# Hybrid MLA and forgetting-attention block with gated branches and output projection

A Trainium2 kernel in Tile, and a series of changes to it. Each change is traced through the code, then its result is given.

The kernel normalizes and transposes the tokens, then runs sixteen attention stages that alternate the fox branch (`br == 1`) and the MLA branch (`br == 0`) over eight head pairs, and ends in a merge that gates both branches and multiplies by `w_out`. While one stage's attention runs, its `fill` list interleaves the projections of the next stage, with the tensor engine held in program order by `manual_schedule`. Weights arrive by `wload` into raw tiles that rotate over the tags `wraw`, `wraw2` and `wb` (those of `q_mla` go to `wm`, and those of the `later` gates in the merge to `spare_room`), and are then split into high and low parts in tiles of tag `w` or `wb`. Fox, gate and z weights are `Halved`: a peak per weight goes into a lane of an `sc` tile, and one small matmul in `run_` turns the lanes into power-of-two scales. Tile orders conflicting accesses to a tile, and a raw slot returns only after the last read of the raw tile.

## The inputs

The reference program's inputs, by name, type and shape:

~~~text
x: float32 [1, 512, 1024]
meta_tokens: float32 [16, 1024]
pre_norm_g: float32 [1, 1024]
w_in: float32 [1, 1024, 7600]
fox_forget_b: float32 [1, 16]
mla_q_norm_g: float32 [1, 256]
mla_kv_norm_g: float32 [1, 128]
w_uq: float32 [1, 256, 1536]
w_ukv: float32 [1, 128, 2048]
w_br_mla: float32 [1, 1024, 1024]
w_br_fox: float32 [1, 1024, 1024]
w_out: float32 [1, 1024, 1024]
post_norm_g: float32 [1, 1024]
~~~

## The kernel

This version passes the check below. Parts that the changes do not touch are left out, as marked.

~~~python
import math
from contextlib import ExitStack, nullcontext
import numpy as np
import concourse.bass as bass
import concourse.tile as tile
from concourse import mybir
from concourse.masks import make_identity
from concourse._compat import with_exitstack
F32 = mybir.dt.float32
F32R = mybir.dt.float32r
F16 = mybir.dt.float16
BF16 = mybir.dt.bfloat16
I32 = mybir.dt.int32
AF = mybir.ActivationFunctionType
ALU = mybir.AluOpType
AX = mybir.AxisListType
PSUM = bass.MemoryType.PSUM
DRAM = bass.MemoryType.DRAM
D = 1024
S = 512
META = 16
L = S + META
NH = 16
KD = D // 128
EPS = 1e-6
R_Q = 256
R_KV = 128
NOPE = 64
ROPE = 32
HD = 64
THETA = 10000.0
O_CQ, O_ZM, O_FQ, O_FK, O_FV, O_F, O_ZF, O_GA, O_GB = 0, 416, 1440, 2464, 3488, 4512, 4528, 5552, 6576
NSM = R_Q + R_KV + ROPE + NH
SC_MLA = 1.0 / math.sqrt(NOPE + ROPE)
SC_FOX = 4.0 / math.sqrt(HD)
NEG = -1.0e30
PSCALE = 512.0
GRP = ((0, 1, 2), (3,))
SF_STEP = 272
PN_STEP = 5
HALF = 272
CUT = 240
ROW = 16
ROW16 = 16
def f32(ap):
    return ap.bitcast(F32)
@with_exitstack
def block_kernel(ctx: ExitStack, tc: tile.TileContext, x, meta_tokens, pre_norm_g, w_in, fox_forget_b,
# ... lines 49 to 55 left out
    wbr = [w_br_mla[0].rearrange("(k p) f -> p k f", p=128), w_br_fox[0].rearrange("(k p) f -> p k f", p=128)]
    wuq = w_uq[0].rearrange("(k p) f -> p k f", p=128)
    wukv = w_ukv[0]
    const = ctx.enter_context(tc.tile_pool(name="const", bufs=1))
    dram = ctx.enter_context(tc.tile_pool(name="dram", bufs=1, space=DRAM))
    ident = const.tile([128, 128], F32, tag="ident", name="ident")
    make_identity(nc, ident)
    eps_t = const.tile([128, 32], F32, tag="eps", name="eps_t")
    nc.gpsimd.memset(eps_t[:, 0:1], EPS)
    nc.gpsimd.memset(eps_t[:, 1:2], 4.0 * EPS)
    uTh, uTl = [const.tile([128, KD, L], F32R, tag=f"token{n}", name=n) for n in ("uTh", "uTl")]
    hTh, hTl = (const.tile([128, KD, ROW16 + L - META], F16, tag=f"token{n}", name=n)[:, :, ROW16 - META :] for n in ("hTh", "hTl"))
    spread = const.tile([128, 128], BF16, tag="spread", name="spread")
    nc.gpsimd.memset(spread, 2.0 ** -14)
    su = const.tile([128, 16], F32, tag="su", name="su")
    padp = ctx.enter_context(tc.tile_pool(name="padp", bufs=1, side="right"))
    pad = padp.tile([128, 40], F32, tag="pad", name="pad")
    c_dram = dram.tile([NH, L], F32, tag="cdram", name="c_dram")
    qpe_dram = dram.tile([NH, 2, 2, 16, S], F32, tag="qpedram", name="qpe_dram")
    wp = ctx.enter_context(tc.tile_pool(name="wp", bufs=3))
    UP = 16
    uid = [0]
    written, sums_out = [False], []
    behind, lead, exps, held, first, halved, lowered = [], [], [], [], [], {}, {}
    def dma(out, src, start=None):
        with tc.issue_after(sums_out[0]) if written[0] and sums_out else nullcontext():
            ins = (start or nc.sync.dma_start)(out=out, in_=src)
        if written[0]:
            tc.keep_in_program_order(ins)
        return ins.ins
    def mm(*a, **k):
        nc.tensor.matmul(*a, **k)
    def tps(*a):
        nc.tensor.transpose(*a)
    def split_lo(eng, lo, src, hi):
        return eng.tensor_tensor(out=lo, in0=src, in1=f32(hi), op=ALU.subtract)
    loads, more = [0], [None]
    def mla_room():
        return more[0].tile([128, 640], F32, tag="wm", name=f"wraw{uid[0]}", bufs=1)
    def wload(srcs, room=None):
        uid[0] += 1
        u = uid[0]
        loads[0] += room is None
        if room is not None:
            raw = room()
        elif more[0] is not None and loads[0] % 7 > 4:
            raw = more[0].tile([128, 1024], F32, tag="wraw2", name=f"wraw{u}")
        elif cycle[0] and loads[0] % cycle[0] < 2:
            raw = f32(wp.tile([128, 1088], F32R, tag="wb", name=f"wraw{u}", bufs=2)[:, 0:1024])
        else:
            raw = wp.tile([128, 1024], F32, tag="wraw", name=f"wraw{u}")
        n = 0
        parts = []
        for src in srcs:
            dims = src.shape[1:]
            w = int(np.prod(dims))
            names = "abcd"[: len(dims)]
            pat = f"p ({' '.join(names)}) -> p {' '.join(names)}"
            rv = raw[:, n : n + w].rearrange(pat, **{c: d for c, d in zip(names, dims)})
            dma(rv, src)
            parts.append((n, w))
            n += w
        return u, raw, parts, n
    low, rooms, cycle = [nc.gpsimd], [0], [5]
    def room_of(u, up=0):
        rooms[0] += 1
        tag, n = ("wb", 2) if rooms[0] % 3 == 0 else ("w", 4)
        return [wp.tile([128, 1088], F32R, tag=tag, name=f"{a}{u}", bufs=n)[:, up : up + 1024] for a in ("w", "wl")]
    def half_rooms(u):
        w = wp.tile([128, 1088], F32R, tag="w", name=f"w{u}", bufs=4)
        return w[:, 0:512], w[:, 512:1024]
    def wsplit(ld, up=0):
        u, raw, parts, n = ld
        if n > 512:
            wh, wl = room_of(u, up)
        else:
            wh, wl = half_rooms(u)
        with tc.issue_after(behind[0]) if behind else nullcontext(), tc.high_priority(offset=first[0]) if first else nullcontext():
            nc.scalar.copy(wh[:, :n], raw[:, :n])
        with tc.issue_after(held[0]) if held else nullcontext():
            split_lo(low[0], wl[:, :n], raw[:, :n], wh[:, :n])
        return [(wh[:, o : o + w], wl[:, o : o + w]) for o, w in parts]
    def wunit(srcs):
        return wsplit(wload(srcs))
    def weights(srcs, wrap, up=0):
        st = {}
        def load():
            if "l" not in st:
                st["l"] = wload(srcs())
        def get():
            load()
            return wrap(wsplit(st["l"], up))
        get.load = load
        return get
    scp = ctx.enter_context(tc.tile_pool(name="scp", bufs=6))
    scale_bank, on, junk = [None], [nc.vector], []
    def scales(ws):
        st = {}
        def peak(j):
            raw = ws[j].load()[1]
            if "sc" not in st:
                st["sc"] = scp.tile([128, 16], F32, tag="sc", name=f"sc{ws[0].src and uid[0]}")
            mp = st["sc"][:, 0:2].bitcast(BF16)[:, j : j + 1]
            if on[0] is nc.scalar:
                with nc.allow_low_precision("a bound that becomes a power of two"):
                    tc.keep_in_program_order(nc.scalar.activation(junk[0], raw, AF.Abs, accum_out=mp))
            else:
                tc.keep_in_program_order(nc.vector.tensor_reduce(out=mp, in_=raw, op=ALU.max, axis=AX.X, apply_absolute_value=True))
        def run_():
            if "done" in st:
                return
            st["done"] = True
            for w in ws:
                w.peak()
            sc, n = st["sc"], len(ws)
            ps = scale_bank[0](f"scale{uid[0]}")[:, 0:n]
            mm(ps, spread, sc[:, 0:2].bitcast(BF16)[:, 0:n], start=True, stop=True)
            t, inv, r = (sc[:, o : o + n] for o in (3, 7, 11))
            with tc.high_priority(offset=200):
                nc.vector.tensor_scalar(out=t.bitcast(I32), in0=ps.bitcast(I32), scalar1=0x7F800000, scalar2=0x00800000,
                                        op0=ALU.bitwise_and, op1=ALU.bitwise_or)
                nc.vector.reciprocal(inv, t)
                nc.gpsimd.tensor_scalar(out=r, in0=t, scalar1=su[:, 5:6], scalar2=1.0, op0=ALU.mult, op1=ALU.mult)
            for j, w in enumerate(ws):
                w.s, w.r = inv[:, j : j + 1], r[:, j : j + 1]
        for j, w in enumerate(ws):
            w.scale, w.at = run_, j
            w.lift = lambda j=j: peak(j)
    class Halved:
        def __init__(self, src, room=None):
            self.src, self.room, self.ld, self.seen, self.scale, self.made = src, room, None, False, None, None
        def load(self):
            if self.ld is None:
                self.ld = wload([self.src()], self.room)
            return self.ld
        def peak(self):
            if not self.seen:
                self.seen = True
                self.lift()
        def __call__(self):
# ... lines 196 to 201 left out
            room = wp.tile([128, 1088], F32R, tag="w", name=f"w{u}", bufs=4)
# ... lines 203 to 213 left out
    def by_k(part, nk):
        h, l = (t.rearrange("p (k f) -> p k f", k=nk) for t in part)
        return (lambda k: h[:, k, :]), (lambda k: l[:, k, :])
    def passes(ps, wh, wl, ah, al, nk, sl):
        n = 0
        for k in range(nk):
            for w, a in ((wh, ah), (wh, al), (wl, ah)):
                mm(ps, w(k), a(k)[:, sl], start=(n == 0), stop=(n == 3 * nk - 1))
                n += 1
    thp = ctx.enter_context(tc.tile_pool(name="thp", bufs=5, side="right"))
    cctx = ExitStack()
    cqk = cctx.enter_context(tc.tile_pool(name="cqk", bufs=1))
    cTh, cTl = (cqk.tile([128, 3, ROW + L - META], F32R, tag=n, name=n)[:, :, ROW - META :] for n in ("cTh", "cTl"))
    accp = ctx.enter_context(tc.tile_pool(name="accp", bufs=3, space=PSUM))
    def acc(name):
        return accp.tile([128, 512], F32, tag="acc", name=name)
    ths = {}
    def unit(name, getw, act, nk, sls, done, banks=None):
        st = {}
        out = []
        def prep():
            if "w" not in st:
                st["w"] = getw()
            return True
# ... lines 238 to 261 left out
    REAL = [slice(META, L)]
    ALLT = [slice(0, HALF), slice(HALF, L)]
    def u_act(k):
        return hTh[:, k, :], hTl[:, k, :]
    def cq_act(k):
        return cTh[:, k, :], cTl[:, k, :]
    def ckv_act(k):
        return cTh[:, 2, :], cTl[:, 2, :]
    def win_w(off, i, room=None):
        return Halved(lambda: win[:, :, off + 128 * i : off + 128 * i + 128], room)
    def run(steps):
        for _, fn in steps:
            fn()
    fctx = ExitStack()
    hlp = fctx.enter_context(tc.tile_pool(name="hlp", bufs=2))
    fx = fctx.enter_context(tc.tile_pool(name="fx", bufs=1))
    KP = [fx.tile([128, L], F32R, tag=n, name=n) for n in ("KPH", "KPL")]
    nc.vector.memset(f32(KP[1]), 0.0)
    hls = {}
    def hl_done(key, n, w, getw=None):
        def done(i, ps):
            if i == 0:
                hls[key] = hlp.tile([128, 2, n], F32R, tag=f"hl{key[0]}", name="hl" + "".join(map(str, key)))
# ... lines 285 to 294 left out
    def q_fox(pr):
        w = win_w(O_FQ, pr)
        return unit(f"fq{pr}", w, u_act, KD, REAL, hl_done(("q", 1, pr), S, S, w))
    def k_fox(pr):
        w = win_w(O_FK, pr)
        return unit(f"fk{pr}", w, u_act, KD, ALLT, hl_done(("k", 1, pr), L, HALF, w), keybank[0])
    lctx = ExitStack()
    with ExitStack() as ph:
        pa = ph.enter_context(tc.tile_pool(name="pa", bufs=2))
        pa1 = ph.enter_context(tc.tile_pool(name="pa1", bufs=1))
        pal = lctx.enter_context(tc.tile_pool(name="pal", bufs=1, side="right"))
        ppt = ph.enter_context(tc.tile_pool(name="ppt", bufs=2, space=PSUM))
        pps = ph.enter_context(tc.tile_pool(name="pps", bufs=2, space=PSUM, side="right"))
        warm = pa1.tile([1, 16], F32, tag="warm", name="warm")
# ... lines 309 to 311 left out
        def load_h(t):
            pool, tag = (wp, "wraw") if t < 3 else (pa, "ht")
            hts[t] = pool.tile([128, D], F32, tag=tag, name=f"ht{t}")
# ... lines 315 to 322 left out
        g8 = pa1.tile([KD, 128], F32, tag="g8", name="g8")
        nc.sync.dma_start(g8, pre_norm_g[0].rearrange("(k p) -> k p", p=128))
        gcol = pa1.tile([128, KD], F32, tag="gcol", name="gcol")
        load_h(1)
        wsh = pa1.tile([128, KD, NSM], F32R, tag="wsh", name="wsh")
        wsl = pa1.tile([128, KD, NSM], F32R, tag="wsl", name="wsl")
        wsr = []
        nsm0 = NSM - NH
        for c in range(4):
            r = pa.tile([128, 2, NSM], F32, tag="wsr", name=f"wsr{c}", bufs=4)
# ... lines 333 to 335 left out
        def small_hi(c, copy):
            return copy(wsh[:, 2 * c : 2 * c + 2, :], wsr[c])
        def small_lo(c, eng):
            cs = slice(2 * c, 2 * c + 2)
            return eng.tensor_tensor(out=wsl[:, cs, :], in0=wsr[c], in1=f32(wsh[:, cs, :]), op=ALU.subtract)
        for t in (2, 4, 3):
            load_h(t)
        gq = pa1.tile([128, R_Q + R_KV], F32, tag="gq", name="gq")
        nc.sync.dma_start(gq[:, 0:R_Q], mla_q_norm_g[0:1].broadcast_to([128, R_Q]))
        nc.sync.dma_start(gq[:, R_Q:], mla_kv_norm_g[0:1].broadcast_to([128, R_KV]))
        rt = pa1.tile([128, 5, 4, 16], F32, tag="rt", name="rt")
        nc.sync.dma_start(rt, rope_tok)
        fb = pa1.tile([NH, 1], F32, tag="fb", name="fb")
        nc.sync.dma_start(fb, fox_forget_b.rearrange("a h -> h a"))
        fa = pal.tile([NH, 3, L], F32, tag="fa", name="fa")
        nc.gpsimd.memset(fa[:, 2], 0.0)
        fT = thp.tile([128, L], F32, tag="th", name="fT")[0:NH]
        def rstd(dst, ss, n, epsc, rows, pin=lambda ins: ins):
            pin(nc.scalar.activation(dst, ss, AF.Sqrt, bias=eps_t[:rows, epsc : epsc + 1], scale=1.0 / n))
            pin(nc.vector.reciprocal(dst, dst))
        nc.vector.tensor_reduce(out=su[0:KD, 8:9].bitcast(BF16)[:, 0:1], in_=g8, op=ALU.max, axis=AX.X, apply_absolute_value=True)
        hns, sts, pts0, squared = {}, {}, {}, {}
        def squares(t, pin):
            rows = 128 if t < 4 else META
            ht = hts[t]
            hn = hns[t] = pa.tile([128, D], F32, tag="hn", name=f"hn{t}", bufs=3)
            st1 = sts[t] = pa.tile([128, 16], F32, tag="st1", name=f"st1_{t}")
# ... lines 363 to 372 left out
        def scaled(t, pin):
            rows = 128 if t < 4 else META
            for sl in halves if t == 0 else [slice(0, D)]:
                pin(nc.vector.tensor_scalar(out=hns[t][:rows, sl], in0=hts[t][:rows, sl], scalar1=sts[t][:rows, 1:2],
                                            scalar2=None, op0=ALU.mult))
        def turn(t, which=range(2)):
            rows = 128 if t < 4 else META
            for half in which:
                pt = acc(f"pt{t}_{half}").rearrange("p (a b) -> p a b", a=4) if t in (1, 4) else \
                    ppt.tile([128, 4, 128], F32, tag="pt", name=f"pt{t}_{half}")
# ... lines 383 to 396 left out
        def turned_all(t):
            rows, d0 = (128, META + 128 * t) if t < 4 else (META, 0)
            for half in range(2):
                um = pa.tile([128, 4, 16], F32, tag="um", name=f"um{t}_{half}")
# ... lines 401 to 407 left out
        def widened(t, half, lo):
            ks, ts = slice(4 * half, 4 * half + 4), slice(META + 128 * t, META + 128 * t + 128)
            if lo:
                nc.gpsimd.tensor_copy(hTl[:, ks, ts], f32(uTl[:, ks, ts]))
            else:
                nc.gpsimd.tensor_copy(uTh[:, ks, ts], hTh[:, ks, ts])
        def narrowed(t):
            ts = slice(META + 128 * t, META + 128 * t + 128)
            rest = pa.tile([128, D], F32, tag="hn", name=f"rest{t}", bufs=3).rearrange("p (k s) -> p k s", k=KD)
# ... lines 417 to 420 left out
        def small(t, which, ks=range(KD)):
            d0, q0 = (META + 128 * t, 0) if t < 4 else (0, R_Q)
            if t not in psms:
                psms[t] = acc("psm4") if t == 4 else pps.tile([128, 512], F32, tag="psm", name=f"psm{t}")
# ... lines 425 to 431 left out
        def back(t):
            rows, d0, q0 = (128, META + 128 * t, 0) if t < 4 else (META, 0, R_Q)
            psm = psms[t]
            sm = pa.tile([128, NSM], F32, tag="sm", name=f"sm{t}")
            st2 = pa.tile([128, 16], F32, tag="st2", name=f"st2_{t}")
# ... lines 437 to 441 left out
            tm = [pa.tile([128, 2, 16], F32, tag="tm", name=f"tm{t}"), psm[:, NSM : NSM + 32].rearrange("p (c f) -> p c f", c=2)]
# ... lines 443 to 454 left out
        def latent(t, sm):
            rows, d0, q0 = (128, META + 128 * t, 0) if t < 4 else (META, 0, R_Q)
            k0 = R_Q + R_KV
            pc = pps.tile([128, 4, 128], F32, tag="pc", name=f"pc{t}", bufs=1)
# ... lines 459 to 476 left out
        gps = ppt.tile([128, 4, 128], F32, tag="pt", name="gps")
# ... lines 478 to 549 left out
        scale_bank[0] = lambda name: ppt.tile([128, 4, 128], F32, tag="pt", name=name)[:, 0]
# ... lines 551 to 586 left out
        nc.sync.dma_start(c_dram, fa[:, 0])
    scale_bank[0] = acc
    PAIRED = [i + 4 * j for i in range(4) for j in range(2)]
    gates = [(i, br) for br in (1, 0) for i in PAIRED]
    thx = [None]
    def gate_unit(room=None, w=None):
        i, br = gates.pop(0)
        w = w or win_w((O_GA, O_GB)[br], i, room)
        def done(_, ps):
            if len(ths) % 7 > 4:
                ths[i, br] = thx[0].tile([128, S], F32, tag="thx", name=f"th{i}{br}")
            else:
                ths[i, br] = thp.tile([128, L], F32, tag="th", name=f"th{i}{br}")[:, 0:S]
            nc.scalar.activation(ths[i, br], ps, AF.Tanh, scale=w.r)
        return unit(f"pg{i}{br}", w, u_act, KD, REAL, done)
    with ExitStack() as att:
        att.enter_context(tc.manual_schedule(engines={mybir.EngineType.PE}))
        ac = att.enter_context(tc.tile_pool(name="ac", bufs=1))
        aw = att.enter_context(tc.tile_pool(name="aw", bufs=2))
        cycle[0] = 7
        more[0] = att.enter_context(tc.tile_pool(name="wx", bufs=2))
        stp = att.enter_context(tc.tile_pool(name="stp", bufs=1, space=PSUM))
        ovp = att.enter_context(tc.tile_pool(name="ovp", bufs=1, space=PSUM))
        def bank(tag):
            return lambda name: stp.tile([128, 512], F32, tag=tag, name=name)
        def ov_bank(name):
            return ovp.tile([128, 512], F32, tag="ov", name=name)
        def two(tag):
            return lambda name: bank(tag + name[-1])(name)
        keybank[0] = lambda name: bank("b0")(name) if name[-1] == "0" else acc(name)
        cb = [[thp.tile([128, L], F32, tag="th", name=f"cb{n}{h}") for h in range(2)] for n in "pm"]
        QP = ac.tile([128, S], F32R, tag="QP", name="QP")
        maskt = ac.tile([128, L + 16], BF16, tag="maskt", name="maskt")
        junk.append(ac.tile([128, 1024], BF16, tag="junk", name="junk"))
        on[0] = nc.scalar
        nc.gpsimd.memset(maskt, 0.0)
        nc.gpsimd.affine_select(out=maskt[:, 400:L], in_=maskt[:, 400:L], pattern=[[-1, 128]], base=0,
                                channel_multiplier=1, compare_op=ALU.is_ge, fill=NEG)
        pn = [ac.tile([128, n, 2, 128], F16, tag=f"pn{g}", name=f"pn{g}") for g, n in enumerate((17, 9))]
        ptt = ac.tile([128, 18, 512], F16, tag="pt", name="pt")
        pts = [ptt.rearrange("p (t h) c -> p h t c", h=2)[:, h] for h in range(2)]
        vh = ac.tile([128, 9, 128], F16, tag="vh", name="vh")
        vps = [ac.tile([128, 9, 128], F16, tag=f"vp{s}", name=f"vp{s}") for s in range(2)]
# ... lines 630 to 633 left out
        masks, normed, whole = [], [], []
        wuqh = wuq.rearrange("p k (h e) -> p k h e", e=NOPE + ROPE)
        def load_qp(pr):
            dma(f32(QP), qpe_dram[2 * pr : 2 * pr + 2].rearrange("h i x f s -> (h i x f) s"))
        def q_mla(pr):
            ld = []
            def load():
                if not ld:
                    ld.append(wload([wuq[:, :, 192 * pr : 192 * pr + 192], wukv[:, 256 * pr : 256 * pr + 256]], mla_room))
            def get():
                load()
                u, raw, _, _ = ld[0]
                wh, wl = half_rooms(u)
                cuts = [(raw[:, 0:384].rearrange("p (b e) -> p b e", e=96)[:, :, 0:NOPE], lambda t: t[:, 0:256].rearrange("p (b e) -> p b e", e=NOPE)),
                        (raw[:, 384:640].rearrange("p (h a e) -> p a h e", h=2, a=2), lambda t: t[:, 256:512].rearrange("p (a h e) -> p a h e", a=2, h=2))]
                for src, to in cuts:
                    with tc.issue_after(behind[0]) if behind else nullcontext():
                        nc.scalar.copy(to(wh), src)
                for src, to in cuts:
                    split_lo(nc.gpsimd, to(wl), src, to(wh))
                w = mw[pr] = [(wh[:, o : o + 128], wl[:, o : o + 128]) for o in range(0, 512, 128)]
                return (lambda k: w[k][0]), (lambda k: w[k][1])
            get.load = load
            halves = hl_done(("q", 0, pr), S, S)
            def q_done(i, ps):
                halves(i, ps)
                if pr:
                    load_qp(pr)
            return unit(f"mq{pr}", get, cq_act, 2, REAL, q_done)
        def pe_unit(g):
            def room():
                if g == 0:
                    return [ptt[:, 8 * n : 8 * n + 8].rearrange("p a b -> p (a b)").bitcast(F32).rearrange("p (c s) -> p c s", c=4)
                            for n in range(2)]
                return gT[0][:, 4:8], gT[1][:, 4:8]
            def results(x):
                if g == 0:
                    return gT[x][:, 4:6]
                return room()[x][:, 2:4]
            if g == 0:
                nc.sync.dma_start(room()[0][:, 0:2], rope_pe)
            out = []
            w = {}
            def half(xi, ws=None):
                if ws:
                    w[0] = ws
                return (lambda k: w[0][2 * xi + k][0]), (lambda k: w[0][2 * xi + k][1])
            def srcs():
                if g:
                    tc.keep_in_program_order(nc.sync.dma_start(room()[0][:, 0:2], rope_pe))
                return [wuqh[:, k, 8 * g : 8 * g + 8, NOPE + 16 * x : NOPE + 16 * x + 16]
                        for x in range(2) for k in range(2)]
            for xi in range(2):
                get = (lambda: half(1)) if xi else weights(srcs, lambda ws: half(0, ws))
                def done(i, ps, xi=xi):
                    r0, tt = room()
                    for cs in range(2):
                        nc.vector.tensor_tensor(out=tt[:, 2 * xi + cs], in0=ps, in1=r0[:, cs], op=ALU.mult)
                out += unit(f"ppe{g}{xi}", get, cq_act, 2, REAL, done)
            def rest(x):
                tt, rr = room()[1], results(x)
                with nullcontext() if g else tc.issue_after(masks[0]):
                    nc.gpsimd.tensor_tensor(out=tt[:, x], in0=tt[:, x], in1=tt[:, 3 - x], op=(ALU.subtract, ALU.add)[x])
                hi, lo = rr[:, 0], rr[:, 1]
                nc.gpsimd.tensor_copy(hi.bitcast(F32R), tt[:, x])
                split_lo(nc.gpsimd, lo.bitcast(F32R), tt[:, x], hi)
                if g:
                    store(x, 0, 8)
                else:
                    for h in range(2):
                        for i in range(2):
                            r = 64 * h + 32 * i + 16 * x
                            dma(f32(QP[r : r + 16]), rr[16 * h : 16 * h + 16, i])
            def store(x, a, b):
                for i in range(2):
                    dma(qpe_dram[8 * g + a : 8 * g + b, i, x], results(x)[16 * a : 16 * b, i])
            return out, rest, store
        mw = {}
        def k_mla(pr):
            return unit(f"mk{pr}", lambda: by_k(mw[pr][2], 1), ckv_act, 1, ALLT, hl_done(("k", 0, pr), L, HALF), two("b"))
        vsc = {}
        def v_unit(br, pr):
# ... lines 716 to 721 left out
            def done(i, ps):
                if i == 0:
                    st["sc"] = aw.tile([128, 16], F32, tag="vsc", name=f"vsc{br}{pr}", bufs=4)
# ... lines 725 to 752 left out
            def tr():
                dma(vps[br], vh.rearrange("p t c -> p (t c)"), nc.sync.dma_start_transpose)
            return unit(f"v{br}{pr}", get, act, nk, ALLT, done, two("c")), [(0, tr)]
        sils = {}
        def z_unit(br, pr):
            w = win_w((O_ZM, O_ZF)[br], pr)
            def done(i, pz):
                sil = aw.tile([128, S], F32, tag="sil", name=f"sil{br}{pr}")
# ... lines 761 to 770 left out
        def attention(br, pr):
# ... lines 772 to 774 left out
            q, k = hls["q", br, pr], hls["k", br, pr]
            def sets(h, b, c0, w):
                hs = slice(64 * h, 64 * h + 64)
                qs, ks = slice(128 * b, 128 * b + 128), slice(c0, c0 + w)
# ... lines 779 to 784 left out
            def sf_of(h, b):
                o, n = SF_STEP * (b % 3), 144 + 128 * b
                return sfs[b // 3][:, h, o : o + n]
            last_set = (4, 2)[br]
            def added(h, b, c0, c1):
                if not br:
                    return [(c0, c1, maskt[:, 384 - 128 * b + c0 : 384 - 128 * b + c1])]
                d = META + 128 * b if b else 0
                return [(a, e, cb[n][h][:, a:e]) for n, a, e in ((0, c0, min(c1, d)), (1, max(c0, d), c1)) if a < e]
# ... lines 794 to 805 left out
            def scores():
                for t in ("nb", "su", "ri"):
                    sums[t] = aw.tile([128, 2, 4], F32, tag=t, name=f"{t}{nm_}")
                for g in range(2):
                    sfs[g] = aw.tile([128, 2, (2 * SF_STEP + 400, L)[g]], F32, tag=f"sf{g}", name=f"sf{nm_}{g}", bufs=1)
# ... lines 811 to 834 left out
            def inverse(su, ri):
                nc.vector.scalar_tensor_tensor(out=su, in0=su, scalar=1.0 / PSCALE, in1=su, op0=ALU.mult, op1=ALU.min)
                return nc.vector.reciprocal(ri, su).ins
            def norm(g):
                def fn():
# ... lines 840 to 846 left out
                    mt = aw.tile([128, 2, nb_, META], F32, tag=f"mt{g}", name=f"mt{nm_}{g}", bufs=1)
# ... lines 848 to 861 left out
                    def high(b, h):
                        sf, hi, _, rib = parts(b, h)
                        normed[:] = [nc.scalar.activation(hi, sf, AF.Copy, scale=rib).ins]
                    def lower(b, h):
                        sf, hi, lo, rib = parts(b, h)
                        nc.vector.scalar_tensor_tensor(out=lo, in0=sf, scalar=rib, in1=hi, op0=ALU.mult, op1=ALU.subtract)
# ... lines 868 to 900 left out
        def stores(a, b):
            written[0] = True
            for x in range(2):
                store0(x, a, b)
            written[0] = False
        def bias(pr):
            return [nc.sync.dma_start(cb[0][h], c_dram[2 * pr + h : 2 * pr + h + 1].broadcast_to([128, L])).ins
                    for h in range(2)][1:]
        def masked_bias():
            for h in range(2):
                plain, masked = cb[0][h], cb[1][h]
                with tc.issue_after(lead[0]) if lead else nullcontext():
                    nc.gpsimd.tensor_copy(masked[:, 0:META], plain[:, 0:META])
                    masks[:] = [nc.gpsimd.affine_select(out=masked[:, META:].rearrange("p (b c) -> p b c", c=128),
                                            in_=plain[:, META:].rearrange("p (b c) -> p b c", c=128),
                                            pattern=[[0, 4], [-1, 128]], base=0, channel_multiplier=1,
                                            compare_op=ALU.is_ge, fill=NEG).ins]
        def in_order():
            written[0] = True
        stages = [(br, pr) for pr in range(NH // 2) for br in (1, 0)]
        vts = {}
        def feed(br, pr):
            q = (q_mla, q_fox)[br](pr)
            k = (k_mla, k_fox)[br](pr)
            v, vts[br, pr] = v_unit(br, pr)
            return q, k, v
        def ahead(steps):
            fns = [fn for _, fn in steps if hasattr(fn, "load")]
            for n, fn in enumerate(fns):
                fn.nxt = [f.load for f in fns[n + 1 : n + 4] if not hasattr(f, "halved")]
        v, vts[1, 0] = v_unit(1, 0)
        pe0, rest0, store0 = pe_unit(0)
        pe_rest = [(0, lambda x=x: rest0(x)) for x in range(2)]
        g = gate_unit(w=early[1])
        opening = pe0 + v + [(0, in_order)] + g[:4]
        begun = g[4:]
        zs = {pr: (z_unit(1, pr), z_unit(0, pr)) for pr in range(NH // 2)}
        feeds = {n: feed(*stages[n]) for n in range(1, len(stages))}
        last_gates = [gate_unit() for _ in range(3)]
        tail = gate_unit()
        after = [gate_unit() for _ in range(2)]
        def halves_of(units):
            ws = [u[0][1].halved for u in units]
            scales(ws)
            return ws
        sets = [halves_of(((tail, *after) if n + 1 == len(stages) else zs[pr + 1]) if not br else feeds[n + 2] if n + 2 < len(stages) else last_gates)
                for n, (br, pr) in enumerate(stages)]
        first_z = halves_of(zs[0])
        def call(*fns):
            return [(0, fn) for fn in fns]
        def peaks(ws, engine):
            on[0] = engine
            for w in ws:
                w.peak()
        def after_keys(w, pr):
            behind[:] = [halved[("k", 0, pr), 1]]
            w()
            behind.clear()
        def loads_of(ws):
            return call(*[w.load for w in ws])
        fills, middles = [], []
        for si, (br, pr) in enumerate(stages):
            last = si + 1 == len(stages)
            ws = sets[si]
            if br == 1:
                za, zb = zs[pr]
                q, k, v = feeds[si + 1]
                fill = (vts[br, pr] if pr else begun) + za + q + zb[:3] + k + zb[3:5] + v + call(ws[0]) + zb[5:] + call(lambda ws=ws, p=stages[si + 1]: after_keys(ws[1], p[1]))
                middles.append([])
            else:
                q, k, v = last_gates if last else feeds[si + 1]
                if last:
                    fill = vts[br, pr] + q + k + v[:2] + call(ws[0].scale, ws[0]) + v[2:] + call(ws[1])
                else:
                    fill = vts[br, pr] + q + k[:KD] + v[:4] + call(ws[0].scale, ws[0]) + v[4:8] + call(lambda n=si + 1: peaks(sets[n][2:], nc.vector)) + v[8:] + call(ws[1]) + k[KD:]
                middles.append([sets[si - 1][2]])
            if br and si:
                fill += sum(map(loads_of, sets[si + 2 : si + 3]), [])
            if si == 5:
                pe, rest1, _ = pe_unit(1)
                fill[20:20] = pe
            fills.append(fill)
        ahead(opening + sum(fills, []) + tail)
        for w in first_z:
            w.load()
        run(pe0)
        sums_out[:] = bias(0)
        behind.clear()
        for r in (64, 32, 96):
            nc.sync.dma_start(f32(KP[0][r : r + ROPE]), f32(KP[0][0:ROPE]))
# ... lines 991 to 993 left out
        gT += [const.tile([128, KD, S], F32, tag=f"tokenuT{n}", name=f"gT{i}") for i, n in enumerate("hl")]
        for w in first_z:
            w.peak()
        run(opening[len(pe0) : -4])
        first_z[0].scale()
# ... lines 999 to 1005 left out
        for si, (br, pr) in enumerate(stages):
# ... lines 1007 to 1012 left out
            if si == 0:
                run(fill[:5])
                run(vts[1, 0] + pe_rest)
                n0()
                bias(1)
                low[0] = nc.vector
                for ahead_ in [fn.prep for _, fn in fill[5:] if hasattr(fn, "prep")][:2]:
                    first[:] = [60]
                    with tc.issue_after(whole[0]):
                        ahead_()
                    first.clear()
                low[0] = nc.gpsimd
                n1()
                for w in sets[0]:
                    w.peak()
                run(fill[5:9])
                for w in sets[1] + sets[2]:
                    w.load()
                run(fill[9:])
            else:
                if si == 1:
                    stores(2, 4)
                run(fill[:3])
                if si == 2:
                    stores(4, 8)
                run(fill[3:5])
                if si == 1:
                    behind[:] = exps[:1]
                if si == 2:
                    behind.clear()
                n0()
                if pr and not (br or last):
                    bias(pr + 1)
                if br:
                    sets[si][0].scale()
                for job in middles[si]:
                    job()
                if not br and si > 1:
                    run(loads_of(sets[si]))
                run(fill[5:9])
                run(fill[9:11])
                if br:
                    behind[:] = [halved[("k", 1, pr), 1]]
                run(fill[11:12])
                if br:
                    behind.clear()
                n1()
                if not br:
                    if last:
                        peaks(sets[si][:1], nc.scalar)
                        peaks(sets[si][1:], nc.vector)
                    else:
                        peaks(sets[si], nc.scalar)
                        peaks(sets[si + 1][:2], nc.vector)
                if not (br or last):
                    masked_bias()
                if 6 <= si < 8:
                    written[0] = True
                    rest1(si - 6)
                    written[0] = False
                run(fill[12:])
            written[0] = False
            if si == 1:
                behind[:] = [halved[("k", 1, 1), 0]]
            late = [va]
        run(tail[:4])
        after[1][0][1].halved()
        va()
        run(tail[4:])
    more[0], cycle[0], on[0] = None, 0, nc.vector
    fctx.close()
    cctx.close()
    low[0] = nc.vector
    with ExitStack() as mg:
        mg.enter_context(tc.manual_schedule(engines={mybir.EngineType.PE}))
        m1 = mg.enter_context(tc.tile_pool(name="m1", bufs=1, side="right"))
        mgg = ExitStack()
        m2 = mgg.enter_context(tc.tile_pool(name="m2", bufs=1))
        HK = KD // 2
        gh, gl = (m2.tile([128, KD, S], F32R, tag=n, name=n) for n in ("gh", "gl"))
        thx[0] = mgg.enter_context(tc.tile_pool(name="thx", bufs=2))
        sp = mgg.enter_context(tc.tile_pool(name="sp", bufs=5, space=PSUM))
        tb = [m1.tile([128, HK, 512], F32, tag=f"tb{n}", name=f"tb{n}") for n in range(4)]
        a1 = [m1.tile([128, HK, 256], F32R, tag=n, name=n) for n in ("a1h", "a1l")]
        a2 = [m1.tile([128, HK, S], F32R, tag=n, name=n) for n in ("a2h", "a2l")]
        mx = gT[0]
        sh, sl = [], []
        def spare_room(n, dt):
            return m1.tile([128, 1024], dt, tag=f"room{n}", name=f"room{n}_{uid[0]}")
        def sum_rooms():
            for n in "hl":
                t = const.tile([128, 2, 1024], F32R, tag=f"tokenhT{n}", name=f"sums{n}")
                sh.extend(t[:, j].rearrange("p (k s) -> p k s", k=HK) for j in range(2))
            sl.extend(spare_room(n, F32R).rearrange("p (k s) -> p k s", k=HK) for n in range(4))
        def halved_g(br):
            for k in range(KD):
                nc.scalar.copy(gh[:, k], gT[br][:, k])
                split_lo(nc.vector, gl[:, k], gT[br][:, k], gh[:, k])
        def py(i, br):
            def get():
                return by_k(wunit([wbr[br][:, :, 128 * i : 128 * i + 128]])[0], KD)
            def done(_, ps):
                nc.vector.scalar_tensor_tensor(out=gT[br][:, i], in0=ths[i, br], scalar=1.0, in1=ps, op0=ALU.add, op1=ALU.mult)
# ... lines 1116 to 1122 left out
        def tsum(n, half):
            ks = slice(2 * half, 2 * half + 2)
            t11, t12, t22, t21 = (t[:, ks] for t in tb)
            out, a, b = ((t11, t12, t11), (t12, t22, t12), (t22, t22, t11), (t21, t21, t22))[n]
            nc.vector.tensor_tensor(out=out, in0=a, in1=b, op=ALU.subtract)
# ... lines 1128 to 1138 left out
        def split_to(to, src):
            nc.scalar.copy(to[0], src)
            split_lo(nc.vector, to[1], src, to[0])
# ... lines 1142 to 1144 left out
        def comb(out, p, q, op=ALU.subtract):
            nc.vector.tensor_tensor(out=out, in0=p, in1=q, op=op)
        def pair_py(i, br):
# ... lines 1148 to 1151 left out
            X, Y, Z = (sp.tile([128, 512], F32, tag="s", name=f"{n}{i}{br}")[:, 0:256] for n in "xyz")
# ... lines 1153 to 1155 left out
            def take(src):
# ... lines 1157 to 1162 left out
                return to
            def prod(ps, a, w, first, last):
                q = 0
                for k in range(HK):
# ... lines 1167 to 1170 left out
            def gated(dst, th, ts, ps, add):
                if add:
                    held[:] = [nc.vector.tensor_tensor(out=dst, in0=ps, in1=dst, op=ALU.add).ins]
                return nc.vector.scalar_tensor_tensor(out=dst, in0=th[:, ts], scalar=1.0, in1=dst if add else ps, op0=ALU.add, op1=ALU.mult)
# ... lines 1175 to 1198 left out
            prod(Z, S4, w22, False, True)
            gated(c12, th2, lo_, Z, True)
            held[:] = [read]
            prod(X, A22, t4, False, True)
            closed[i] = gated(c21, th1, up, X, False).ins
        closed = {}
        pairs = [pair_py(i, 1) for i in range(HK)]
        with tc.issue_after(normed[0]):
            split_to(A11, g11)
            split_to(A22, g22)
            comb(g22, g21, g22, ALU.add)
            split_to(S1, g22)
        run(after[0])
        next(pairs[0])
        with tc.issue_after(normed[0]):
            comb(g21, g11, g21)
            comb(g11, g22, g11)
            split_to(S2, g11)
            next(pairs[0])
        run(after[1])
        with tc.issue_after(normed[0]):
            split_to(A12, g12)
            comb(g12, g12, g11)
            split_to(S3, g21)
            split_to(S4, g12)
        def bank_s(name):
            return sp.tile([128, 512], F32, tag="s", name=name)
        scale_bank[0] = bank_s
        later = [gate_unit(lambda n=n: spare_room(n % 4, F32)) for n in range(len(gates))]
        lws = [u[0][1].halved for u in later]
        for n in range(0, len(lws), 2):
            scales(lws[n : n + 2])
        for i in range(HK):
            for w in lws[2 * i : 2 * i + 2]:
                w.peak()
            for at in pairs[i]:
                if at:
                    lws[2 * i].scale()
# ... lines 1237 to 1263 left out
        o1 = mg.enter_context(tc.tile_pool(name="o1", bufs=1))
        op5 = mg.enter_context(tc.tile_pool(name="op5", bufs=5, space=PSUM))
        yo, xr = (o1.tile([128, 4, D], F32, tag=n, name=n) for n in ("yo", "xr"))
        gp = o1.tile([128, D], F32, tag="gp", name="gp")
        ss = pad[:, 16:32].rearrange("p (t n) -> p t n", t=4)
        jk = op5.tile([128, 512], F32, tag="po", name="jk")
# ... lines 1270 to 1273 left out
        def plain(kb, n, c):
            k0 = HK * kb + 2 * c
            return by_k(wunit([wout[:, k0 : k0 + 2, 512 * n : 512 * n + 512]])[0], 2)
        def summed(n, c):
            uid[0] += 1
            raw = tb[n][:, 2 * c : 2 * c + 2].rearrange("p k f -> p (k f)")
            return by_k(wsplit((uid[0], raw, [(0, 1024)], 1024))[0], 2)
# ... lines 1281 to 1286 left out
        pin = tc.keep_in_program_order
        def block(ps, a, t0, w, c, r, first, last, cs=slice(0, 512)):
            q = 0
            for kk in range(2):
                k = 2 * c + kk
                ts = slice(t0 + 128 * r, t0 + 128 * r + 128)
                for x, b in ((a[0], w[0]), (a[1], w[0]), (a[0], w[1])):
                    mm(ps[r][:, cs], x[:, k, ts], b(kk)[:, cs], start=(first and c == 0 and q == 0), stop=(last and c == 1 and q == 5),
                       skip_group_check=True)
                    q += 1
        def product(ps, a, t0, getw, first, last):
            for c in range(2):
                w = getw(c)
                for r in range(2):
                    block(ps, a, t0, w, c, r, first, last)
        def squares_of(src, t, n, w=512):
            nc.scalar.activation(jk[:, :w], src, AF.Square, accum_out=ss[:, t, n : n + 1])
        def first_sum(t, n):
            pin(nc.vector.tensor_scalar(out=ss[:, t, 2:3], in0=ss[:, t, n : n + 1], scalar1=1.0 / D, scalar2=4.0 * EPS,
                                        op0=ALU.mult, op1=ALU.add))
        def scaled_g(t, sl, src=None):
            pin(nc.vector.tensor_tensor(out=yo[:, t, sl], in0=yo[:, t, sl] if src is None else src, in1=gp[:, sl], op=ALU.mult))
        def finish_t(t, n, order):
# ... lines 1310 to 1315 left out
        X, Z = ([op5.tile([128, 512], F32, tag="po", name=f"{n}{r}") for r in range(2)] for n in "xz")
        Y = [acc(f"y{r}") for r in range(2)]
# ... lines 1318 to 1360 left out
_INS = ['x', 'meta_tokens', 'pre_norm_g', 'w_in', 'fox_forget_b', 'mla_q_norm_g', 'mla_kv_norm_g', 'w_uq', 'w_ukv',
        'w_br_mla', 'w_br_fox', 'w_out', 'post_norm_g']
_OUTS = [((1, S, D), 'float32')]
def _rope_tables():
# ... lines 1365 to 1373 left out
    pe = np.stack([np.tile(cos[META:].T, (8, 1)), np.tile(sin[META:].T, (8, 1))], axis=1)
    return {'rope_tok': tok, 'rope_pe': np.ascontiguousarray(pe)}
def kernel(**inputs):
# ... lines 1377 to 1383 left out
    for name in _INS + ['rope_tok', 'rope_pe']:
        a = np.ascontiguousarray(inputs[name] if name in inputs else tables[name])
        arrays[f"in_{name}_dram"] = a
        args.append(nc.dram_tensor(f"in_{name}_dram", a.shape, _mybir.dt.from_np(a.dtype), kind="ExternalInput").ap())
    for i, (shape, dtype) in enumerate(_OUTS):
        dt = _mybir.dt.from_np(np.dtype(dtype))
        args.append(nc.dram_tensor(f"out_{i}_dram", shape, dt, kind="ExternalOutput").ap())
# ... lines 1391 to 1395 left out
~~~

## The check

Each version is built for the chip and then run in the instruction-level simulator with its race detector on. The run must end, and the outputs must be finite and agree with the reference within bounds. A version can fail by a data race (a PSUM bank conflict among them), a semaphore race, a deadlock, NaN or inf, wrong values, a read of memory that it has not written, or a refusal by the build. The simulator fills memory that was never written with NaN and refuses most reads of bytes that still belong to an earlier tile. Tile gives a tile its slot at its first write; tiles of one tag take their slots in the order in which the code first writes them, while other ready work may be reordered; a deadlock over slots is found when the kernel is built.

## Change 1, to the kernel above

~~~diff
--- before.py
+++ after.py
@@ -1033,7 +1033,7 @@
                 if si == 1:
                     stores(2, 4)
                 run(fill[:3])
-                if si == 2:
+                if si == 3:
                     stores(4, 8)
                 run(fill[3:5])
                 if si == 1:
@@ -1043,12 +1043,8 @@
                 n0()
                 if pr and not (br or last):
                     bias(pr + 1)
-                if br:
-                    sets[si][0].scale()
                 for job in middles[si]:
                     job()
-                if not br and si > 1:
-                    run(loads_of(sets[si]))
                 run(fill[5:9])
                 run(fill[9:11])
                 if br:
~~~

The change moves `stores(4, 8)` from the third stage to the fourth and drops the early `scale()` and `loads_of(sets[si])` calls from the stage loop. Two things are to be checked: whether `qpe_dram` holds heads 4 to 7 before `load_qp` reads them, from `gT` bytes still intact, and whether every weight in `sets[si]` is still loaded and scaled before its first use.

`stages` alternates `(1, pr)` and `(0, pr)`, so `load_qp(2)`, called by the `q_done` of `feeds[5]`, runs in the fill of `si == 4`, and `load_qp(3)` in that of `si == 6`. They read heads 4 to 7; heads 2 and 3 still come from `stores(2, 4)` at `si == 1`. The store at `si == 3` stands before both reads, and the dependence through the tile `qpe_dram` makes each load wait for its completion, as the Trainium skill's DMA page requires. Its source `gT[x][:, 4:6]` is reused by `pe_unit(1)`, whose steps enter the fill of `si == 5`, so the bytes are intact.

For odd `si`, the `peaks` calls over `sets[si]` reach `ws[j].load()`. For `si > 1` the load of `sets[si][1]` now comes later, still after `middles`, and the raw seven loads back is split before it; `sets[si][0]` is then, except at `si == 5`, loaded by the first step of `q` through `nxt`, as before the change. `ws[0].scale` follows `vts`, `q`, eight steps of `k` and four of `v`, or two whole gate units in the last stage, hence inside `run(fill[12:])`.

For even `si`, the stage before has peaked all three members. The scale then comes with `call(ws[0])`: the printed `si == 0` branch runs that step on `sets[0]` after peaks alone. Every weight is loaded and scaled before use.

Verdict: it passes the check.

Result: the version passed the check.

## Change 2, on top of change 1

This one passes the check and is taken as given; some later changes start from it.

~~~diff
--- before.py
+++ after.py
@@ -41,7 +41,7 @@
 HALF = 272
 CUT = 240
 ROW = 16
-ROW16 = 16
+ROW16 = 32
 def f32(ap):
     return ap.bitcast(F32)
 @with_exitstack
@@ -90,15 +90,13 @@
     def split_lo(eng, lo, src, hi):
         return eng.tensor_tensor(out=lo, in0=src, in1=f32(hi), op=ALU.subtract)
     loads, more = [0], [None]
-    def mla_room():
-        return more[0].tile([128, 640], F32, tag="wm", name=f"wraw{uid[0]}", bufs=1)
     def wload(srcs, room=None):
         uid[0] += 1
         u = uid[0]
-        loads[0] += room is None
+        loads[0] += 1
         if room is not None:
             raw = room()
-        elif more[0] is not None and loads[0] % 7 > 4:
+        elif more[0] is not None and loads[0] % 8 > 4:
             raw = more[0].tile([128, 1024], F32, tag="wraw2", name=f"wraw{u}")
         elif cycle[0] and loads[0] % cycle[0] < 2:
             raw = f32(wp.tile([128, 1088], F32R, tag="wb", name=f"wraw{u}", bufs=2)[:, 0:1024])
@@ -148,7 +146,7 @@
         get.load = load
         return get
     scp = ctx.enter_context(tc.tile_pool(name="scp", bufs=6))
-    scale_bank, on, junk = [None], [nc.vector], []
+    scale_bank = [None]
     def scales(ws):
         st = {}
         def peak(j):
@@ -156,11 +154,7 @@
             if "sc" not in st:
                 st["sc"] = scp.tile([128, 16], F32, tag="sc", name=f"sc{ws[0].src and uid[0]}")
             mp = st["sc"][:, 0:2].bitcast(BF16)[:, j : j + 1]
-            if on[0] is nc.scalar:
-                with nc.allow_low_precision("a bound that becomes a power of two"):
-                    tc.keep_in_program_order(nc.scalar.activation(junk[0], raw, AF.Abs, accum_out=mp))
-            else:
-                tc.keep_in_program_order(nc.vector.tensor_reduce(out=mp, in_=raw, op=ALU.max, axis=AX.X, apply_absolute_value=True))
+            tc.keep_in_program_order(nc.vector.tensor_reduce(out=mp, in_=raw, op=ALU.max, axis=AX.X, apply_absolute_value=True))
         def run_():
             if "done" in st:
                 return
@@ -603,8 +597,8 @@
         att.enter_context(tc.manual_schedule(engines={mybir.EngineType.PE}))
         ac = att.enter_context(tc.tile_pool(name="ac", bufs=1))
         aw = att.enter_context(tc.tile_pool(name="aw", bufs=2))
-        cycle[0] = 7
-        more[0] = att.enter_context(tc.tile_pool(name="wx", bufs=2))
+        cycle[0] = 8
+        more[0] = att.enter_context(tc.tile_pool(name="wx", bufs=3))
         stp = att.enter_context(tc.tile_pool(name="stp", bufs=1, space=PSUM))
         ovp = att.enter_context(tc.tile_pool(name="ovp", bufs=1, space=PSUM))
         def bank(tag):
@@ -617,8 +611,6 @@
         cb = [[thp.tile([128, L], F32, tag="th", name=f"cb{n}{h}") for h in range(2)] for n in "pm"]
         QP = ac.tile([128, S], F32R, tag="QP", name="QP")
         maskt = ac.tile([128, L + 16], BF16, tag="maskt", name="maskt")
-        junk.append(ac.tile([128, 1024], BF16, tag="junk", name="junk"))
-        on[0] = nc.scalar
         nc.gpsimd.memset(maskt, 0.0)
         nc.gpsimd.affine_select(out=maskt[:, 400:L], in_=maskt[:, 400:L], pattern=[[-1, 128]], base=0,
                                 channel_multiplier=1, compare_op=ALU.is_ge, fill=NEG)
@@ -639,7 +631,7 @@
             ld = []
             def load():
                 if not ld:
-                    ld.append(wload([wuq[:, :, 192 * pr : 192 * pr + 192], wukv[:, 256 * pr : 256 * pr + 256]], mla_room))
+                    ld.append(wload([wuq[:, :, 192 * pr : 192 * pr + 192], wukv[:, 256 * pr : 256 * pr + 256]]))
             def get():
                 load()
                 u, raw, _, _ = ld[0]
@@ -948,14 +940,6 @@
         first_z = halves_of(zs[0])
         def call(*fns):
             return [(0, fn) for fn in fns]
-        def peaks(ws, engine):
-            on[0] = engine
-            for w in ws:
-                w.peak()
-        def after_keys(w, pr):
-            behind[:] = [halved[("k", 0, pr), 1]]
-            w()
-            behind.clear()
         def loads_of(ws):
             return call(*[w.load for w in ws])
         fills, middles = [], []
@@ -965,17 +949,17 @@
             if br == 1:
                 za, zb = zs[pr]
                 q, k, v = feeds[si + 1]
-                fill = (vts[br, pr] if pr else begun) + za + q + zb[:3] + k + zb[3:5] + v + call(ws[0]) + zb[5:] + call(lambda ws=ws, p=stages[si + 1]: after_keys(ws[1], p[1]))
+                fill = (vts[br, pr] if pr else begun) + za + q + zb[:3] + k + zb[3:5] + v + call(ws[0]) + zb[5:] + call(ws[1])
                 middles.append([])
             else:
                 q, k, v = last_gates if last else feeds[si + 1]
                 if last:
-                    fill = vts[br, pr] + q + k + v[:2] + call(ws[0].scale, ws[0]) + v[2:] + call(ws[1])
+                    fill = vts[br, pr] + q + k[:4] + call(ws[0]) + k[4:] + v + call(ws[1])
                 else:
-                    fill = vts[br, pr] + q + k[:KD] + v[:4] + call(ws[0].scale, ws[0]) + v[4:8] + call(lambda n=si + 1: peaks(sets[n][2:], nc.vector)) + v[8:] + call(ws[1]) + k[KD:]
+                    fill = vts[br, pr] + q + k[:KD] + v[:4] + call(ws[0]) + v[4:] + k[KD:] + call(ws[1])
                 middles.append([sets[si - 1][2]])
-            if br and si:
-                fill += sum(map(loads_of, sets[si + 2 : si + 3]), [])
+            if si + 2 < len(stages):
+                fill += loads_of(sets[si + 2])
             if si == 5:
                 pe, rest1, _ = pe_unit(1)
                 fill[20:20] = pe
@@ -1025,10 +1009,7 @@
                 n1()
                 for w in sets[0]:
                     w.peak()
-                run(fill[5:9])
-                for w in sets[1] + sets[2]:
-                    w.load()
-                run(fill[9:])
+                run(fill[5:])
             else:
                 if si == 1:
                     stores(2, 4)
@@ -1053,13 +1034,8 @@
                 if br:
                     behind.clear()
                 n1()
-                if not br:
-                    if last:
-                        peaks(sets[si][:1], nc.scalar)
-                        peaks(sets[si][1:], nc.vector)
-                    else:
-                        peaks(sets[si], nc.scalar)
-                        peaks(sets[si + 1][:2], nc.vector)
+                for w in sets[si + 1] if not last else ():
+                    w.peak()
                 if not (br or last):
                     masked_bias()
                 if 6 <= si < 8:
@@ -1075,7 +1051,7 @@
         after[1][0][1].halved()
         va()
         run(tail[4:])
-    more[0], cycle[0], on[0] = None, 0, nc.vector
+    more[0], cycle[0] = None, 0
     fctx.close()
     cctx.close()
     low[0] = nc.vector
@@ -1210,7 +1186,7 @@
             comb(g21, g11, g21)
             comb(g11, g22, g11)
             split_to(S2, g11)
-            next(pairs[0])
+        next(pairs[0])
         run(after[1])
         with tc.issue_after(normed[0]):
             split_to(A12, g12)
~~~

## Change 3, on top of change 2

~~~diff
--- before.py
+++ after.py
@@ -1009,7 +1009,13 @@
                 n1()
                 for w in sets[0]:
                     w.peak()
-                run(fill[5:])
+                run(fill[5:9])
+                for w in sets[1]:
+                    w.load()
+                run(fill[9:-5])
+                for w in sets[1]:
+                    w.peak()
+                run(fill[-5:])
             else:
                 if si == 1:
                     stores(2, 4)
@@ -1024,6 +1030,7 @@
                 n0()
                 if pr and not (br or last):
                     bias(pr + 1)
+                sets[si][0].scale()
                 for job in middles[si]:
                     job()
                 run(fill[5:9])
~~~

The change loads and peaks `sets[1]` inside the first stage and calls `sets[si][0].scale()` after `n0()` in every later stage. Two things are to be checked: whether the raw slots taken by `sets[1]` come free before the in-order peaks need their data, and whether each `scale()` finds its peaks written and an `acc` bank obtainable at that point of the PE order.

Eleven loads precede `sets[1]`: seven for the opening and `first_z`, one for `q_mla(0)`, three for `sets[0]`. Its two loads have residues 4 and 5 of `loads[0] % 8`, one slot of `wraw` and one of `wraw2`. `sets[0][1]` and `sets[0][2]` hold two of the three `wraw` slots; the other older holders of the two tags are opening and z weights. Their splits belong to the opening or to `za` and `zb`, coded by the end of `fill[9:-5]`.

The in-order peaks of `sets[1]` stand after that slice, so no split they wait for lies behind them. `fill[-5:]` holds one `zb` step, `call(ws[1])` and the three loads of `sets[2]`, residues 6, 7 and 0. The `wb` slots were freed by `q_mla(0)` and `sets[0][0]`.

Stage `si - 1` peaks `sets[si]` after its `n1()`, and `run_` repeats `w.peak()` under the `seen` guard, so lanes are full before each matmul. At `scale()` the stage has run `fill[:5]`: one `vts` step and four steps of a `REAL` unit, which keeps one of three `acc` banks open. The other two banks were last held by the stage's score tiles, whose readers come earlier, so the scale matmul obtains one, and `tensor_scalar` releases it.

Verdict: it passes the check.

Result: the version passed the check.

## Change 4, on top of change 2

~~~diff
--- before.py
+++ after.py
@@ -635,7 +635,7 @@
             def get():
                 load()
                 u, raw, _, _ = ld[0]
-                wh, wl = half_rooms(u)
+                wh, wl = room_of(u)
                 cuts = [(raw[:, 0:384].rearrange("p (b e) -> p b e", e=96)[:, :, 0:NOPE], lambda t: t[:, 0:256].rearrange("p (b e) -> p b e", e=NOPE)),
                         (raw[:, 384:640].rearrange("p (h a e) -> p a h e", h=2, a=2), lambda t: t[:, 256:512].rearrange("p (a h e) -> p a h e", a=2, h=2))]
                 for src, to in cuts:
@@ -1009,7 +1009,13 @@
                 n1()
                 for w in sets[0]:
                     w.peak()
-                run(fill[5:])
+                run(fill[5:9])
+                for w in sets[1]:
+                    w.load()
+                run(fill[9:-5])
+                for w in sets[1]:
+                    w.peak()
+                run(fill[-5:])
             else:
                 if si == 1:
                     stores(2, 4)
@@ -1024,6 +1030,7 @@
                 n0()
                 if pr and not (br or last):
                     bias(pr + 1)
+                sets[si][0].scale()
                 for job in middles[si]:
                     job()
                 run(fill[5:9])
~~~

The change gives `q_mla` its split weights from `room_of` instead of `half_rooms`, loads and peaks `sets[1]` in the first stage, and scales `sets[si]` after `n0()`. Two things are to be checked: whether the `w` and `wb` slots can hold `wh` and `wl` until the last read of `mw[pr]` alongside raw loads, and whether each `scale()` follows the peaks of its set.

`room_of` draws both `wh` and `wl` from `wb` when `rooms[0] % 3 == 0`. In attention `Halved` takes its own `w` tile and the 512-wide PE split uses `half_rooms`, so `rooms` counts the `q_mla` calls and the third gets `wb`. Before that call's load come seven opening weights (fox q, k and v of pair 0, the rope unit, one gate and two z), two `q_mla` loads and 3 + 2 + 3 + 2 + 3 + 2 for `sets[0]` to `sets[5]`: 24 in all. Its own load has `loads[0] % 8 == 1` and lands in `wb`; the one before, `sets[5][1]`, has residue 0 and lands there too.

`wb` has two slots, now both raw. `nc.scalar.copy(to(wh), src)` needs a third. The call's own raw is freed only by the `split_lo` reads, which need `wh`. The other raw waits for `call(ws[1])` a stage later, and the scale matmul of that set stands behind the `mq2` matmuls in PE order. Even its release would not suffice, since raw, `wh` and `wl` are three tiles in two slots.

At the second place, `sets[1]` is peaked before `fill[-5:]`, later sets one stage ahead, and `run_` peaks all members, so each `scale()` is sound. The circle over `wb` never opens.

Verdict: it deadlocks.

Result: the version deadlocked.

~~~text
DeadlockException: Deadlock detected!
Tile w25_2283 (needed by I-2285, InstTensorCopy from kernel.py::643) is waiting for a slot of tag 'wb' of pool 'wp' (bufs=2); all of that tag's slots are held by wraw24_2128, wraw25_2224.
Tile wraw31_2742 (needed by I-2743, InstDMACopy from kernel.py::82) is waiting for a slot of tag 'wraw2' of pool 'wx' (bufs=3); all of that tag's slots are held by wraw23_2126, wraw29_2502, wraw30_2740.
Tile wraw34_3008 (needed by I-3009, InstDMACopy from kernel.py::82) is waiting for a slot of tag 'wraw' of pool 'wp' (bufs=3); all of that tag's slots are held by wraw26_2387, wraw27_2389, wraw28_2391.
Tile w29_2630 (needed by I-2631, InstTensorCopy from kernel.py::132) is waiting for a slot of tag 'w' of pool 'wp' (bufs=4); all of that tag's slots are held by w18_2122, w20_2366, w21_2383, w22_2549.
[cut]
~~~

## Change 5, to the kernel above

~~~diff
--- before.py
+++ after.py
@@ -965,17 +965,16 @@
             if br == 1:
                 za, zb = zs[pr]
                 q, k, v = feeds[si + 1]
-                fill = (vts[br, pr] if pr else begun) + za + q + zb[:3] + k + zb[3:5] + v + call(ws[0]) + zb[5:] + call(lambda ws=ws, p=stages[si + 1]: after_keys(ws[1], p[1]))
+                fill = (vts[br, pr] if pr else begun) + za + q + zb[:3] + k + zb[3:5] + v + call(ws[0].scale, ws[0]) + zb[5:] + call(ws[1])
+                fill += loads_of(sets[si + 1])
                 middles.append([])
             else:
                 q, k, v = last_gates if last else feeds[si + 1]
                 if last:
-                    fill = vts[br, pr] + q + k + v[:2] + call(ws[0].scale, ws[0]) + v[2:] + call(ws[1])
+                    fill = vts[br, pr] + q + k[:4] + call(ws[0].scale, ws[0]) + k[4:] + v + call(ws[1])
                 else:
-                    fill = vts[br, pr] + q + k[:KD] + v[:4] + call(ws[0].scale, ws[0]) + v[4:8] + call(lambda n=si + 1: peaks(sets[n][2:], nc.vector)) + v[8:] + call(ws[1]) + k[KD:]
+                    fill = vts[br, pr] + q + k[:KD] + v[:4] + call(ws[0].scale, ws[0]) + v[4:] + k[KD:] + call(ws[1]) + loads_of(sets[si + 1])
                 middles.append([sets[si - 1][2]])
-            if br and si:
-                fill += sum(map(loads_of, sets[si + 2 : si + 3]), [])
             if si == 5:
                 pe, rest1, _ = pe_unit(1)
                 fill[20:20] = pe
@@ -1025,10 +1024,7 @@
                 n1()
                 for w in sets[0]:
                     w.peak()
-                run(fill[5:9])
-                for w in sets[1] + sets[2]:
-                    w.load()
-                run(fill[9:])
+                run(fill[5:])
             else:
                 if si == 1:
                     stores(2, 4)
~~~

The change loads `sets[si + 1]` at the end of each fill, drops the earlier loads and one group of peaks, and moves several `scale`, `ws[0]` and `ws[1]` calls. Two things are to be checked: whether each raw slot in `wraw`, `wraw2` and `wb` is released before the reordered loads need it, and whether each moved call finds its peaks written and its `acc` or `w` slot obtainable.

The rotation has seven places: `wb` for residues 0 and 1, `wraw` for 2 to 4, `wraw2` for 5 and 6, with 2, 3 and 2 slots; `q_mla` loads into `wm` and is not counted. For even `k` the order is `sets[k]` (a to a+2), `sets[k + 1]` (a+3, a+4) at the end of stage `k`, then `sets[k + 2]` (a+5 to a+7) during stage `k + 1`.

Load a+7 needs a, split in stage `k`. Loads a+8 and a+9, at the end of stage `k + 2`, need a+1 and a+2, split in stage `k` and by `middles` in stage `k + 1`. Loads a+10 and a+11 need `sets[k + 1]`, split in stage `k + 1`. The load of `pe_unit(1)` in stage 5 moves later loads on by one place, and the raws seven back are still split by then. No raw slot waits on a later split.

The dropped peak of `sets[n][2:]` is made by `run_`, which peaks every member before its matmul. At the moved `scale` calls the open units are `v` on the `c` banks, or one z or gate unit on `acc`, so one of three `acc` banks is obtainable. In `br == 0` stages `ws[0]` is at most the fourth `w` tile beside `q`, `k` and `v`; `ws[1]` follows the rest of `k` and `v`, when those units have ended.

Verdict: it passes the check.

Result: the version passed the check.
